# A change to a kernel

A Trainium2 kernel in Tile. Each change is traced through the code before it is run; then its result is given, and at the end why.

## The inputs

From the reference program:

~~~python
D_MODEL = 1024
BATCH = 1
SEQ = 256
DEPTH = 2
DEC_BATCH = 8
DEC_SEQ = 8
PAST_LEN = 2048
PAGE_SIZE = 128
N_MIXERS = 2
N_LAYERS_A = (DEPTH + 1) // 2
N_LAYERS_B = DEPTH // 2
EPS = 1e-6
D_A = 2 * D_MODEL
G_A = 8
DG_A = D_A // G_A
CHUNK_A = 128
H_B = 8
DK_B = D_MODEL // 8
DV_B = 2 * D_MODEL // H_B
D_B = H_B * DV_B
QK_B = 2 * H_B * DK_B
PROJ_B = QK_B + 2 * D_B + 2 * H_B
CONV_B = 4
CHUNK_B = 64
F_BIAS_INIT = 3.0
D_FF = 2816
CONV_F = 3
kernel_name = "hybrid_gmlp_mlstm_convffn_step"
_drawn_inputs = setup_inputs
def setup_inputs(seed: int = 0) -> dict:
    key = jax.random.key(seed)
    ks = jax.random.split(key, 32)
    def nrm(k, shape, scale):
        return jax.random.normal(k, shape, jnp.float32) * scale
    return {
        "x_prompt": nrm(ks[0], (BATCH, SEQ, D_MODEL), 1.0),
        "x_sample": nrm(ks[1], (DEC_BATCH, DEC_SEQ, D_MODEL), 1.0),
        "state_mlstm_C": nrm(ks[2], (N_LAYERS_B, DEC_BATCH, H_B, DK_B, DV_B), 0.1),
        "state_mlstm_n": nrm(ks[3], (N_LAYERS_B, DEC_BATCH, H_B, DK_B), 0.5),
        "state_mlstm_m": nrm(ks[4], (N_LAYERS_B, DEC_BATCH, H_B), 1.0),
        "state_mlstm_conv": nrm(ks[5], (N_LAYERS_B, DEC_BATCH, CONV_B - 1, QK_B), 1.0),
        "state_ffn_conv": nrm(ks[6], (DEPTH, DEC_BATCH, CONV_F - 1, D_FF), 1.0),
        "norm_mix_g": 1.0 + nrm(ks[7], (DEPTH, D_MODEL), 0.02),
        "norm_ffn_g": 1.0 + nrm(ks[8], (DEPTH, D_MODEL), 0.02),
        "final_norm_g": 1.0 + nrm(ks[9], (D_MODEL,), 0.02),
        "a_w_in": nrm(ks[10], (N_LAYERS_A, D_MODEL, 2 * D_A), D_MODEL ** -0.5),
        "a_ln_g": 1.0 + nrm(ks[11], (N_LAYERS_A, D_A), 0.02),
        "a_ln_b": nrm(ks[12], (N_LAYERS_A, D_A), 0.02),
        "a_w_s": nrm(ks[13], (N_LAYERS_A, G_A, CHUNK_A, CHUNK_A), CHUNK_A ** -0.5),
        "a_b_s": 1.0 + nrm(ks[14], (N_LAYERS_A, G_A, CHUNK_A), 0.1),
        "a_w_out": nrm(ks[15], (N_LAYERS_A, D_A, D_MODEL), D_A ** -0.5),
        "b_w_in": nrm(ks[16], (N_LAYERS_B, D_MODEL, PROJ_B), D_MODEL ** -0.5),
        "b_conv_w": nrm(ks[17], (N_LAYERS_B, CONV_B, QK_B), CONV_B ** -0.5),
        "b_conv_b": nrm(ks[18], (N_LAYERS_B, QK_B), 0.02),
        "b_bias_i": nrm(ks[19], (N_LAYERS_B, H_B), 0.1),
        "b_bias_f": F_BIAS_INIT + nrm(ks[20], (N_LAYERS_B, H_B), 0.5),
        "b_gn_g": 1.0 + nrm(ks[21], (N_LAYERS_B, D_B), 0.02),
        "b_w_out": nrm(ks[22], (N_LAYERS_B, D_B, D_MODEL), D_B ** -0.5),
        "f_w_up": nrm(ks[23], (DEPTH, D_MODEL, 2 * D_FF), D_MODEL ** -0.5),
        "f_conv_w": nrm(ks[24], (DEPTH, CONV_F, D_FF), CONV_F ** -0.5),
        "f_conv_b": nrm(ks[25], (DEPTH, D_FF), 0.02),
        "f_w_down": nrm(ks[26], (DEPTH, D_FF, D_MODEL), D_FF ** -0.5),
    }
def setup_inputs(seed=0):
    import zlib
    import numpy as np
    out = dict(_drawn_inputs(seed))
    spreads = {}
    factors = {'final_norm_g': 2.845, 'a_ln_g': 2.909, 'a_ln_b': 2.906, 'b_gn_g': 6.943, 'f_conv_b': 3.72}
    for name, (base, spread) in spreads.items():
        noise = np.random.default_rng([zlib.crc32(name.encode()), seed]).standard_normal(out[name].shape)
        drawn = base * np.exp(spread * noise) if base else spread * noise
        out[name] = __import__('jax').numpy.asarray(drawn.astype(out[name].dtype))
    for name, factor in factors.items():
        out[name] = (out[name] * factor).astype(out[name].dtype)
    return out
~~~

## The kernel

This version passes the check below. Parts that the changes do not touch are left out, as marked.

~~~python
from contextlib import ExitStack, contextmanager
import numpy as np
import concourse.bass as bass
import concourse.bacc as bacc
import concourse.tile as tile
from concourse import mybir
from concourse.bass_utils import run_bass_kernel_spmd
F32 = mybir.dt.float32
F32R = mybir.dt.float32r
I32 = mybir.dt.int32
AF = mybir.ActivationFunctionType
ALU = mybir.AluOpType
MULT, ADD, SUB, MAX = ALU.mult, ALU.add, ALU.subtract, ALU.max
P = 128
EPS = 1e-6
TINY = 1e-37
TP = 256
NB, NS = 8, 8
T = TP + NB * NS
D = 1024
KD = D // P
DA = 2048
KA = DA // P
NH = 8
DK = 128
DV = 256
DFF = 2816
KF = DFF // P
CW = DV + 2
V_MIX, V_FFN, V_FIN, V_GN, V_LG, V_LB, V_CB, V_FB, V_FW, V_CW = 0, 16, 32, 40, 56, 72, 88, 104, 148, 280
NVEC = V_CW + 64
class Net:
    def __init__(self, nc, tc, I, O):
        self.nc, self.tc, self.I, self.O = nc, tc, I, O
    def pin(self, ins):
        self.tc.keep_in_program_order(ins)
    def mm(self, out, lhsT, rhs, start, stop):
        self.pin(self.nc.tensor.matmul(out, lhsT, rhs, start=start, stop=stop))
    def tr(self, out, in_, ident):
        self.pin(self.nc.tensor.transpose(out, in_, ident))
    def tr_some(self, out, in_, ident):
        self.pin(self.nc.tensor.matmul(out, in_, ident, start=True, stop=True, is_transpose=True))
    def mm3(self, out, ah, al, bh, bl, start, stop):
        self.mm(out, ah, bh, start, False)
        self.mm(out, ah, bl, False, False)
        self.mm(out, al, bh, False, stop)
    def weights(self):
        I = self.I
        q = []
        def add(w, b, *groups, k0=0):
            for kn in groups:
                q.append((w, b, k0, kn))
                k0 += kn
# ... lines 54 to 62 left out
        def ffn(l):
            for b in range(2 * KF):
                add(I["f_up"][l], b, 8)
            k0 = 0
            for b in range(KD - 2 * l):
                add(I["f_dn"][l], b, 8, 7, 7)
                if l and b in self.KEEP:
                    add(I["f_dnl"], 0, self.KEEP[b], k0=k0)
                    k0 += self.KEEP[b]
            if l:
# ... lines 73 to 87 stand in the diff
        ffn(1)
        self.wq = q
# ... lines 90 to 98 stand in the diff
        if k0 == 0:
            return cut(self.xx, 0), cut(self.xx, 1024)
        if k0 == 4:
            return cut(self.xx, 2048), cut(self.xl, 0)
        return cut(self.xl, 1024), cut(self.xl, 1536)
    def prefetch(self, n, m):
        nc = self.nc
        while len(self.loaded) < min(n, len(self.wq)):
            w, b, k0, kn = self.wq[len(self.loaded)]
# ... lines 108 to 126 left out
                wh = self.wsp.tile([P, 8, P], F32R, tag="wh", name="wh")
                wl = self.wsp.tile([P, 8, P], F32R, tag="wl", name="wl")
# ... lines 129 to 141 left out
    def behind_split(self):
        with self.tc.issue_after(self.last_split.ins), self.tc.issue_after(self.last_low.ins):
            yield
    def take(self):
        i = self.used
        self.prefetch(i + 1 + self.AHEAD, i + 1 + self.SPLIT_AHEAD)
        self.used += 1
        wl = self.halved[i]
        self.halved[i] = None
        return wl, self.wq[i][3]
    def chunk(self, ps, rhs, first, last):
        (wh, wl), kn = self.take()
        self.rows(ps, wh, wl, kn, rhs, first, last)
    def rows(self, ps, wh, wl, kn, rhs, first, last):
        for k in range(kn):
            xh, xl = rhs(k)
# ... lines 158 to 160 left out
    def block(self, kt, rhs, ps=None):
        if ps is None:
            ps = self.psm.tile([P, 512], F32, tag="pm", name="pm")
        done = 0
        while done < kt:
            kn = self.wq[self.used][3]
            self.chunk(ps, lambda k: rhs(done + k), done == 0, done + kn == kt)
            done += kn
        return ps
# ... lines 170 to 188 left out
    def spread(x):
        return x.rearrange("p (g d s) -> p g d s", g=4, d=2)
    @staticmethod
    def twice(x):
        return x.rearrange("p (g s) -> p g s", g=4).unsqueeze(2).to_broadcast([P, 4, 2, 16])
    def tokens(self, a, t):
        return a[:, (0, P, T - P)[t]:(P, TP, T)[t]]
    def norm_cols(self, parts=None):
        nc = self.nc
        parts = parts or [self.acc]
        pc = self.psa.tile([P, 512], F32, tag="pa", name="pc")
        pv = pc[:, 0:6].rearrange("p (t e) -> p t e", e=2)
# ... lines 201 to 203 left out
        rc = self.tp.tile([P, 3], F32, tag="rc", name="rc", bufs=2)
        ms = self.tp.tile([P, 3], F32, tag="ms", name="ms", bufs=2)
        nc.vector.tensor_scalar(ms, pv[:, :, 0], 1.0 / D, EPS, op0=MULT, op1=ADD)
        nc.gpsimd.tensor_tensor(rc, ms, self.mhalf.to_broadcast([P, 3]), op=ALU.pow)
        self.rc = rc
    def norm_twice(self):
# ... lines 210 to 212 left out
        pc = self.psa.tile([P, 512], F32, tag="pa", name="pc2")
        self.mm(pc[:, 0:2], acc2, self.ones[:, :2], True, True)
        ms = self.tp.tile([P, 1], F32, tag="ms2", name="ms2", bufs=1)
        rc = self.tp.tile([P, 1], F32, tag="rc2", name="rc2", bufs=1)
        nc.vector.tensor_scalar(ms, pc[:, 0:1], 1.0 / D, EPS, op0=MULT, op1=ADD)
        nc.gpsimd.tensor_tensor(rc, ms, self.mhalf, op=ALU.pow)
        self.rc2 = rc
    def norm_row(self):
        nc = self.nc
        rc = self.tp.tile([P, 2, 3], F32R, tag="rc2h", name="rc_hl", bufs=1)
        self.split(rc[:, 0, :], rc[:, 1, :], self.rc)
        dg = self.tp.tile([P, 2, T], F32R, tag="dg", name="dg", bufs=1)
        rc = rc.bitcast(F32)
# ... lines 226 to 230 left out
        pb = self.psa.tile([P, 512], F32, tag="pa", name="pb")
# ... lines 232 to 242 left out
    def norm_root(self, ah, al):
        nc = self.nc
        pb = self.psa.tile([P, 512], F32, tag="pa", name="pb")
# ... lines 246 to 252 left out
        for _ in range(3):
# ... lines 254 to 258 left out
        nc, I = self.nc, self.I
# ... lines 260 to 263 left out
    def enter(self, m):
        self.norm_block(m, V_MIX)
        self.nc.gpsimd.tensor_copy(self.xx[:, m, T:], self.xl[:, m, TP:])
    def x_rhs(self, k):
        return self.xh[:, k, :], self.xl[:, k, :]
    def residual(self, m, ps):
        x = self.xT[:, m, :]
        self.nc.vector.tensor_tensor(x, ps[:, :T], x, op=ADD)
    def residual_norm(self, m, ps, gcol):
# ... lines 273 to 278 stand in the diff
    @contextmanager
    def behind(self, *done):
        with ExitStack() as held:
            for i in done:
                held.enter_context(self.tc.issue_after(i.ins))
            yield
    def layer_a(self):
        nc, tc, I, O = self.nc, self.tc, self.I, self.O
        with tc.tile_pool(name="ya", bufs=1) as yp, tc.tile_pool(name="la", bufs=1) as lp:
# ... lines 288 to 308 left out
                wh = self.wsp.tile([P, 8, P], F32R, tag="wh", name="wh")
                wl = self.wsp.tile([P, 8, P], F32R, tag="wl", name="wl")
# ... lines 311 to 313 left out
                    pr = self.psa.tile([P, 512], F32, tag="pa", name="pr")
# ... lines 315 to 319 left out
            def first_rows(k, pv, wh, wl):
                xs = self.xx[:, k, TP:TP + P]
                xh, xl = [[self.tokens(x[:, k, :], t) for t in range(2)] for x in (self.xh, self.xl)]
# ... lines 323 to 332 left out
            def columns(q, k, pv, wh, wl):
                if q == 0 and k < 2:
                    return first_rows(k, pv, wh, wl)
                xs = self.xx[:, k, TP:TP + P]
                for t in range(2):
                    xh, xl = self.tokens(self.xh[:, k, :], t), self.tokens(self.xl[:, k, :], t)
# ... lines 339 to 346 left out
            def v_gelu(q, pv):
                cs = slice(q * 512, (q + 1) * 512)
                r = slice(64, P)
                vs = lp.tile([P, 512], F32, tag="vs", name="vs", bufs=2)[r]
# ... lines 351 to 358 left out
            for q in range(4):
                pv = [self.psa.tile([P, 512], F32, tag="pa", name="pv") for _ in range(2)] + \
                    [self.psm.tile([P, 512], F32, tag="pm", name="pvs")]
# ... lines 362 to 384 left out
                waiting = pv
# ... lines 386 to 409 left out
            def mix(b):
                g = b // 2
                pm = self.psa.tile([P, 512], F32, tag="pa", name="pmix")
# ... lines 413 to 450 left out
    def ffn(self, l, gnext):
        nc, tc, I, O = self.nc, self.tc, self.I, self.O
        NPAD = 2 + TP + 10 * NB
        NC = NPAD - 2
        with tc.tile_pool(name=f"yf{l}", bufs=1) as yp, tc.tile_pool(name=f"lf{l}", bufs=1) as lp:
# ... lines 456 to 494 left out
            def blk(i, j):
                return self.block(KD, self.x_rhs, self.psa.tile([P, 512], F32, tag="pa", name="pm")
                                  if 3 <= 4 * i + j < 7 else None)
# ... lines 498 to 503 left out
                    p1 = self.psm.tile([P, 512], F32, tag="pm", name="pm")
# ... lines 505 to 519 left out
    def final(self, block, yh, yl, lp):
        nc, I, O = self.nc, self.I, self.O
        pts, rows = {}, []
# ... lines 523 to 532 left out
                pts[q] = [self.psa.tile([P, 512], F32, tag="pa", name="pyt") for _ in range(2)] + \
                    [self.psm.tile([P, 512], F32, tag="pm", name="pyt2")] if q else \
                    [self.psa.tile([P, 512], F32, tag="pa", name="pyt") for _ in range(3)]
# ... lines 536 to 548 left out
        rc = self.tp.tile([P, 3], F32, tag="rc", name="rcf", bufs=2)
# ... lines 550 to 554 left out
        def early(t):
            r, _ = span(t)
            y = lp.tile([P, D], F32, tag="yo", name="yo", bufs=3)[r]
            sq = lp.tile([P, 512], F32, tag="sq_f", name="sq_f", bufs=1)
            for q, n in ((0, 512), (1, 256)):
                z = pts[q][t][r, :n]
                nc.scalar.activation(sq[r, :n], z, AF.Square, scale=1.0 / 32, accum_out=ss[r, t, q:q + 1])
                nc.vector.tensor_tensor(y[:, 512 * q:512 * q + n], z, gB[r, 512 * q:512 * q + n], op=MULT)
            u, w = ms[r, t, 0:1], ms[r, t, 1:2]
            nc.vector.scalar_tensor_tensor(u, ss[r, t, 0:1], EPS, ss[r, t, 1:2], op0=ADD, op1=ADD)
            if t > 0:
                nc.gpsimd.tensor_tensor(w, u, self.mhalf[r], op=ALU.pow)
                nc.vector.scalar_tensor_tensor(vs[:, 0:1] if t == 2 else banks[t][:, TP - 1:TP], u, 32.0, w, op0=MULT, op1=MULT)
            ys[t] = y
        def own(k, t):
            a = banks[t][:, TP:]
            wh, wl = rows[k]
            first, last = k == 0, k == KF - 1
# ... lines 573 to 577 left out
            if t < 2:
                xh, xl = self.tokens(yh[:, k, :T], t), self.tokens(yl[:, k, :], t)
# ... lines 580 to 582 left out
            else:
                xs = yh[:, k, TP:TP + P]
# ... lines 585 to 607 left out
        banks = [self.psm.tile([P, 512], F32, tag="pm", name="py0")] + pts[1][1:]
        vs = lp.tile([P, TP + 1], F32, name="vs_f")[64:]
# ... lines 610 to 619 left out
    def layer_b(self):
        nc, tc, I, O = self.nc, self.tc, self.I, self.O
        mm, mm3 = self.mm, self.mm3
# ... lines 623 to 625 left out
        with ExitStack() as ctx:
# ... lines 627 to 632 left out
            colsT = lp.tile([P, 3, 96], F32, name="cols")
            mk = lp.tile([P, NB + 6], F32, name="mk")
            mxb = lp.tile([P, 64], F32, name="mxb")
            gm = lp.tile([P, 4, NH], F32, name="gm")
# ... lines 637 to 647 left out
            spread, twice = self.spread, self.twice
            def gates(rp):
# ... lines 650 to 663 left out
                def row(name, n=T):
                    return rp.tile([8, n], F32, name=name)
# ... lines 666 to 674 left out
                pg = self.psm.tile([P, 512], F32, tag="pm", name="pg")
# ... lines 676 to 682 left out
                p0 = self.psm.tile([P, 512], F32, tag="pm", name="pm")
# ... lines 684 to 710 left out
                nc.vector.tensor_tensor(wi[:, 64:72], m0, ML, op=SUB)
                nc.scalar.activation(Xf[:, T:392], wi, AF.Exp)
                nc.sync.dma_start(I["rows"][:, :392], Xf)
                nc.vector.tensor_scalar(gnh, self.vecs[:, V_GN:V_GN + 16], 0.5, None, op0=MULT)
                nc.vector.tensor_scalar(g[:, :TP], a[:, :TP], M[:, TP - 1:TP], None, op0=SUB)
                nc.vector.tensor_tensor(seg(g[:, TP:]), seg(a[:, TP:]), ML.unsqueeze(2).to_broadcast([8, NB, NS]), op=SUB)
                nc.scalar.activation(RS[32:40, 0:T], g, AF.Exp)
                nc.sync.dma_start(I["rows"][:, 392:], RS[32:40, TP:T])
                rows_in(0)
# ... lines 720 to 741 stand in the diff
                s = S[h]
                blk = j * NH + h
                pd = pads[(2 * h + j) % 3]
                ps_ = pd[:, 259:].rearrange("p (b e) -> p b e", e=11)
                nc.gpsimd.tensor_copy(ps_[:, :, 0:3], stt[:, blk, :].rearrange("p (b e) -> p b e", e=3))
                nc.vector.tensor_tensor(pd[:, 3:259], ps[:, :TP], self.rb[:, :TP], op=MULT)
                nc.vector.tensor_tensor(ps_[:, :, 3:11], seg(ps[:, TP:T]), seg(self.rb[:, TP:]), op=MULT)
                nc.gpsimd.tensor_copy(nst[:, blk, 0:24].rearrange("p (b e) -> p b e", e=3), ps_[:, :, 8:11])
                nc.gpsimd.tensor_copy(nst[:, blk, 24:27], pd[:, 256:259])
# ... lines 751 to 758 left out
                nc.vector.scalar_tensor_tensor(qs[:, :TP], th[:, :TP], 1.0, cv[:, :TP], op0=ADD, op1=MULT)
                tv, c_ = [x[:, 256:].rearrange("p (b e) -> p b e", e=11)[:, :, 3:11] for x in (th, cv)]
                s["conv"] = nc.vector.scalar_tensor_tensor(seg(qs[:, TP:T]), tv, 1.0, c_, op0=ADD, op1=MULT)
                nm = "kh" if j else "qh"
                n = P if j else TP
                hh = lp.tile([P, n], F32R, tag=nm, name=nm, bufs=1)
                ll = lp.tile([P, n], F32R, tag=nm + "l", name=nm + "l", bufs=1)
                if j:
                    s["ks"] = lp.tile([P, P], F32, tag="ks", name="ks", bufs=1)
# ... lines 768 to 788 stand in the diff
                    nc.scalar.copy(dec, pb[:, 384:392])
                Qd = Qz.rearrange("p (g i r) -> p g i r", g=4, i=2)[:, :, :, :NS]
                nc.vector.scalar_tensor_tensor(Qd, q[:, TP:T].rearrange("p (g i t) -> p g i t", g=4, i=2), 0.5,
                                               pb[:, T:384].rearrange("p (g i t) -> p g i t", g=4, i=2), op0=MULT, op1=MULT)
                w = hp.tile([P, 448], F32, tag="w", name="w", bufs=1)
                nc.vector.scalar_tensor_tensor(w[:, 384:], pb[:, TP:T], colsT[:, 2, h:h + 1], mxb, op0=SUB, op1=MAX)
                with self.behind(*([S[0]["decayed"]] if h == 1 else [])):
                    for (o, c0, t) in ((0, 0, 0), (TP, P, 1)):
                        nc.scalar.activation(w[:, o:o + TP - c0], pb[:, c0:TP], AF.Exp, scale=-1.0, bias=colsT[:, t, h:h + 1])
# ... lines 798 to 805 left out
                Ph = hp.tile([P, 384], F32R, tag="Ph", name="Ph", bufs=1)
                Pl = hp.tile([P, 384], F32R, tag="Pl", name="Pl", bufs=1)
# ... lines 808 to 811 left out
            def sums(h):
                s = S[h]
                if h:
                    nc.gpsimd.tensor_copy(decs[:, h, :], s["rows"][:, 384:392])
                nc.gpsimd.tensor_tensor(nk[:, h, :], s["k"][0][:, TP:T], s["rows"][:, 392:], op=MULT)
            def weigh(h):
                Ph, Pl, _ = S[h]["P"]
                Pf, Pr = S[h]["Pf"]
                self.split(Ph, Pl, Pf[:, :384])
                nc.scalar.activation(Pr, Pf[:, 384:], AF.Copy, scale=mk[:, NB + 5:NB + 6])
# ... lines 822 to 852 stand in the diff
                    nc.scalar.activation(kgh[:, t, :], src, AF.Copy, scale=g)
                    nc.vector.scalar_tensor_tensor(kgl[:, t, :], src, g, kgh[:, t, :].bitcast(F32), op0=MULT, op1=SUB)
                s["kg"] = (kgh, kgl, kz)
            def rows_in(h):
                S[h]["rows"] = lp.tile([P, 456], F32, tag="mb", name="mb", bufs=2)
                nc.sync.dma_start(S[h]["rows"], I["rows"][h:h + 1, :].to_broadcast([P, 456]))
            def state_in(h):
                S[h]["C"] = []
                for i in range(4):
                    C0 = lp.tile([P, 2, CW], F32, tag="C0", name="C0", bufs=8)
                    nc.sync.dma_start(C0, I["C0"][h, :, 2 * i:2 * i + 2, :])
                    S[h]["C"].append(C0)
            def inter(h):
                s = S[h]
                s["num2"] = self.psa.tile([P, 512], F32, tag="pa", name="num")
                for i in range(2):
                    for g in range(4):
                        mm(s["num2"][32 * g:32 * g + 32, :CW], Qz[:, 80 * g + 32 * i:80 * g + 32 * i + 32], s["C"][g][:, i, :],
                           i == 0, False)
            def state_sample(h):
                s = S[h]
                kz = s["kg"][2]
                s["pcs"] = [self.psa.tile([P, 512], F32, tag="pa", name="pcs") for _ in range(4)]
                for i in range(2):
# ... lines 877 to 883 stand in the diff
                for u in range(2):
                    b = 2 * g + u
                    s["decayed"] = nc.scalar.activation(C0[:, u, :DV], C0[:, u, :DV], AF.Copy, scale=dec[:, b:b + 1])
                nc.vector.tensor_tensor(C0[:, :, :DV], C0[:, :, :DV], pcs.rearrange("p (u v) -> p u v", u=2), op=ADD)
                nc.sync.dma_start(O["Cs"][h, :, 2 * g:2 * g + 2, :], C0[:, :, :DV])
# ... lines 889 to 903 stand in the diff
                num, mv, dn = s.pop("num"), mvs[h % 2], dns[h % 2]
                bst = hp.tile([P, 3, 6], F32, tag="bstat", name="bstat", bufs=1)
                for t in range(3):
                    nc.vector.bn_stats(bst[:, t, :], num[t][:, :DV])
                    nc.vector.bn_aggr(mv[:, t, :], bst[:, t:t + 1, :])
                    nc.scalar.activation(dn[:, t:t + 1], num[t][:, DV:DV + 1], AF.Abs)
                rd = hp.tile([P, 3], F32, tag="rd", name="rd", bufs=1)
                nc.vector.tensor_tensor(rd, dn, colsT[:, :, 64 + h], op=MAX)
                nc.vector.scalar_tensor_tensor(rd, rd, EPS, rd, op0=MULT, op1=MULT)
                nc.vector.scalar_tensor_tensor(rd, rd, TINY, mv[:, :, 1], op0=MAX, op1=ADD)
# ... lines 914 to 921 stand in the diff
                nb = hp.tile([P, 3], F32, tag="nb", name="nb", bufs=1)
                with self.behind(*([S[h + 1]["conv"]] if h + 1 < NH else [])):
                    s["nb"] = nc.vector.scalar_tensor_tensor(nb, mv[:, :, 0], -1.0, sl, op0=MULT, op1=MULT)
                for t in range(3):
                    nc.scalar.activation(hn[:, t, :], num[t][:, :DV], AF.Identity, scale=sl[:, t:t + 1], bias=nb[:, t:t + 1])
            def state_prompt(h):
                s = S[h]
# ... lines 929 to 935 stand in the diff
                nc.gpsimd.tensor_copy(nP[:, h:h + 1], Cp[:, DV:DV + 1])
            def o_epi(h, j, ps):
                o = lp.tile([P, T], F32, tag="ob", name="o_b", bufs=1)
                nc.vector.tensor_tensor(o, ps[:, :T], self.rb, op=MULT)
                th = lp.tile([P, T], F32, tag="tho", name="th_o", bufs=4)
                nc.scalar.activation(th, o, AF.Tanh, scale=0.5)
                S[h].setdefault("o", []).append(th)
            def finish(h):
                s = S[h]
                yh = hp.tile([P, 2, T], F32R, tag="yhb", name="yhb", bufs=6)
                yl = hp.tile([P, 2, T], F32R, tag="ylb", name="ylb", bufs=6)
                for e in range(2):
                    pt = self.psa.tile([P, 512], F32, tag="pa", name="phn")
                    for t in range(2):
                        self.tr(pt[:, t * P:(t + 1) * P], hn[:, t, e * P:(e + 1) * P], self.ident)
                    self.tr_some(pt[:, TP:384].rearrange("p (d g s) -> p d g s", d=2, g=4), hn[:, 2, e * P:(e + 1) * P],
                                 self.ident.rearrange("p (g d s) -> p d g s", g=4, d=2))
                    y = self.tp.tile([P, T], F32, tag="yf", name="y_b", bufs=2)
                    nc.vector.scalar_tensor_tensor(y, s["o"][e], 1.0, pt[:, :T], op0=ADD, op1=MULT)
                    g = gnh[:, 2 * h + e:2 * h + e + 1]
# ... lines 956 to 976 stand in the diff
                dns.append(hp.tile([P, 3], F32, name=f"dn{i}"))
                mvs.append(hp.tile([P, 3, 2], F32, name=f"mv{i}"))
            def blk():
                return self.block(KD, self.x_rhs)
            part, done = {}, {}
            def begin(m):
                part[m] = self.psm.tile([P, 512], F32, tag="pm", name="pm")
                n = self.wq[self.used][3]
                self.chunk(part[m], lambda k: Y[8 + k], True, False)
                done[m] = 8 + n
            def hand_over(h):
                inter(h)
                state_sample(h)
                for g in (0, 1):
                    state_out(h, g)
            def close(h):
                for g in (2, 3):
# ... lines 994 to 1080 stand in the diff
            begin(2)
            nc.gpsimd.tensor_tensor(nS, n0, decs, op=MULT)
            ns = lp.tile([P, NH, NB], F32, name="ns")
            with self.behind(S[h]["yl"]):
                nc.vector.tensor_reduce(ns, nk.rearrange("p h (b s) -> p h b s", s=NS), axis=mybir.AxisListType.X, op=ADD)
            nc.vector.scalar_tensor_tensor(nS, ns, 0.5 * KSC, nS, op0=MULT, op1=ADD)
# ... lines 1087 to 1102 left out
    def run(self):
        nc, tc, I, O = self.nc, self.tc, self.I, self.O
        with tc.tile_pool(name="const", bufs=1) as cp, tc.tile_pool(name="xp", bufs=1) as xp, \
                tc.tile_pool(name="wraw", bufs=4) as wraw, tc.tile_pool(name="wsp", bufs=3) as wsp, \
                tc.tile_pool(name="tp", bufs=2) as tp, \
                tc.tile_pool(name="psm", bufs=3, space=bass.MemoryType.PSUM) as psm, \
                tc.tile_pool(name="psa", bufs=5, space=bass.MemoryType.PSUM) as psa:
            self.wraw, self.wsp, self.tp, self.psm, self.psa = wraw, wsp, tp, psm, psa
            self.xv = xp.tile([P, 16 + KD * T], F32, name="xT")
            self.xT = self.xv[:, 16:].rearrange("p (k t) -> p k t", t=T)
# ... lines 1113 to 1118 stand in the diff
            self.mhalf = cp.tile([P, 1], F32, name="mhalf")
            self.weights()
            nc.vector.memset(self.mhalf, -0.5)
            warm = cp.tile([P, 1], F32, name="warm")
            nc.scalar.activation(warm, self.mhalf, AF.Gelu_apprx_tanh)
            nc.vector.memset(self.ones, 1.0)
            pw = psa.tile([P, 512], F32, tag="pa", name="pw")
# ... lines 1126 to 1135 left out
def _blocks(w, order=None):
# ... lines 1137 to 1141 left out
def _lay_out(i):
# ... lines 1143 to 1162 left out
    order = []
    for p in range(KF // 2):
        order += [2 * p, 2 * p + 1, KF + 2 * p, KF + 2 * p + 1]
    a["f_up"] = np.stack([_blocks(i["f_w_up"][l], order) for l in range(2)])
    a["f_dn"] = np.stack([_blocks(i["f_w_down"][l]) for l in range(2)])
    a["f_dnl"] = np.ascontiguousarray(
        i["f_w_down"][1][:, D - TP:].reshape(KF, P, 2, P).transpose(1, 0, 2, 3)).reshape(1, P, 2 * KF, P)
    a["gfin"] = i["final_norm_g"].reshape(1, D)
# ... lines 1171 to 1179 stand in the diff
        g[:, :, c + 32:c + 40] = w[:, 48 * P + 8:].reshape(KD, P, 8)
    a["b_wg"] = np.ascontiguousarray(g.transpose(1, 0, 2))[None]
    a["b_wo"] = _blocks(i["b_w_out"][0])
    a["b_if"] = np.zeros((40, 1 + NB), w.dtype)
    a["b_if"][:8] = np.concatenate([i["b_bias_i"].T, i["state_mlstm_m"][0].T], axis=1)
    a["b_if"][32:, 0] = i["b_bias_f"][0]
    a["b_state"] = np.ascontiguousarray(i["state_mlstm_conv"][0].reshape(24, 16, P).transpose(2, 1, 0))
# ... lines 1187 to 1214 left out
def kernel(**inputs):
    arrays = _lay_out({k: np.asarray(v) for k, v in inputs.items()})
    nc = bacc.Bacc("TRN2", target_bir_lowering=False, num_devices=1)
    I = {k: nc.dram_tensor("in_" + k, v.shape, F32, kind="ExternalInput").ap() for k, v in arrays.items()}
    O = {k: nc.dram_tensor("out_" + k, s, F32, kind="ExternalOutput").ap() for k, s in _OUTS.items()}
    I["rows"] = nc.dram_tensor("rows", (8, 456), F32, kind="Internal").ap()
# ... lines 1221 to 1235 left out
~~~

## The check

Each version is built for the chip and then run in the instruction-level simulator with its race detector on. The run must end, and the outputs must be finite and agree with the reference within bounds. A version can fail by a data race, a semaphore race, a deadlock, NaN or inf, wrong values, a read of memory that it has not written, or a refusal by the build. The simulator fills memory that was never written with NaN and refuses most reads of bytes that still belong to an earlier tile. Tile gives a tile its slot at its first write; tiles of one tag take their slots in the order in which the code first writes them, while other ready work may be reordered; a deadlock over slots is found when the kernel is built. The race detector takes semaphore waits and drains, with what follows from them, as order. Queue order serves between TensorE's matmuls and transposes, except in the row-tile case below; on another engine it does not order a compute instruction's write after an earlier compute instruction's read, whatever the distance. It also counts as data races, when nothing orders them, two engines on one PSUM bank and 32-partition quadrant, reads included; two matmuls from different row tiles of one tiling mode into one bank and quadrant; and two Pool instructions in which different Q7 cores both read or both write the same 16 partitions, the cores being counted from each operand's start partition. A wait on an engine's compute instruction covers its earlier compute instructions. Most reads of SBUF or PSUM bytes last written under another tensor's name are refused, padding included.

## Change 1, to the kernel above

~~~diff
--- before.py
+++ after.py
@@ -73,15 +73,20 @@
                 add(I["f_dnl"], 0, 4, 4, 4, k0=k0)
         ffn(0)
         add(I["b_wg"], 0, 8)
+        w = {}
         for h in range(NH):
-            for r in range(6):
-                if (h, r) == (NH - 1, 4):
-                    add(I["b_wo"], 0, 4, k0=8)
-                    add(I["b_wo"], 1, 6, k0=8)
-                add(I["b_win"], 6 * h + r, 8)
-                for b in self.EARLY_OUT.get((h, r), ()):
-                    add(I["b_wo"], b, 8)
-        add(I["b_wo"], 2, 6, k0=8)
+            for r, n in enumerate("qkot"):
+                w[n, h] = (I["b_win"], 4 * h + r, 8)
+        for p in range(NH // 2):
+            for c in range(4):
+                w["v", p, c] = (I["b_wv"], 4 * p + c, 2)
+        for m in range(KD):
+            w["y", m] = (I["b_wo"], m, 8)
+        for m in range(3):
+            w["z", m] = (I["b_wo"], m, (4, 6, 6)[m])
+        for x in self.order():
+            b = w[x]
+            add(*b, k0=8 * (x[0] == "z"))
         q.append((I["b_wo"], ((0, 12, 4), (1, 14, 2), (2, 14, 2)), 0, 8))
         for b in range(3, KD):
             add(I["b_wo"], b, 8, k0=8)
@@ -90,9 +95,21 @@
         self.loaded, self.halved, self.used = [], [], 0
     AHEAD, SPLIT_AHEAD = 4, 1
     KEEP = {2: 4, 3: 4, 4: 2}
-    EARLY_OUT = {(4, 5): (0, 1), (5, 3): (2,), (5, 5): (3, 4), (6, 3): (5,), (6, 5): (6, 7)}
+    @staticmethod
+    def order():
+        def values(p):
+            return [("v", p, c) for c in range(4)]
+        o = [("q", 0), ("k", 0), *values(0), ("o", 0), ("q", 1), ("k", 1), ("t", 0), ("o", 1), ("t", 1)]
+        for p in range(1, NH // 2):
+            a, b = 2 * p, 2 * p + 1
+            o += [("q", a), ("k", a), *values(p), ("o", a), ("q", b), ("k", b), ("t", a)]
+            if b < NH - 1:
+                o += [("o", b), ("t", b)]
+            if p == 2:
+                o += [("y", m) for m in range(4)]
+        return o + [("y", m) for m in range(4, 8)] + [("z", 0), ("o", 7), ("z", 1), ("t", 7), ("z", 2)]
     def wide(self, w):
-        return 4 if w is self.I["a_wv"] or w is self.I["a_wv0"] else 2 if w is self.I["f_dnl"] else 1
+        return 4 if w is self.I["a_wv"] or w is self.I["b_wv"] or w is self.I["a_wv0"] else 2 if w is self.I["f_dnl"] else 1
     def room(self, k0, n):
         def cut(x, c):
             return x.rearrange("p k c -> p (k c)")[:, c:c + n * P].rearrange("p (k c) -> p k c", c=P)
@@ -273,6 +290,11 @@
         self.residual(m, ps)
         self.norm_block(m, gcol)
         self.square_block(m)
+        if gcol == V_MIX + 8:
+            rows = self.xs[:, m, :].rearrange("p (j g d s) -> p j d g s", j=2, g=4, d=2)
+            xh, xl = [x[:, m, TP:].rearrange("p (g s) -> p g s", g=4) for x in (self.xh, self.xl)]
+            self.nc.gpsimd.tensor_copy(rows[:, :, 0], xh.unsqueeze(1).to_broadcast([P, 2, 4, 16]))
+            self.nc.gpsimd.tensor_copy(rows[:, 0, 1], xl)
     def split(self, yh, yl, y):
         return (self.nc.scalar.copy(yh, y),
                 self.nc.vector.tensor_tensor(yl, y, yh.bitcast(F32), op=SUB))
@@ -720,22 +742,23 @@
                 rows_in(1)
                 nc.scalar.activation(RS[64:72, 0:T], m, AF.Exp, scale=-1.0)
                 nc.vector.tensor_copy(spread(RS2), twice(RS[:, TP:T]))
-                v_epi(0, 0, self.block(KD, self.x_rhs))
-                v_epi(0, 1, self.block(KD, self.x_rhs))
+                for c in range(4):
+                    values(0, c)
                 o_epi(0, 0, self.block(KD, self.x_rhs))
-                o_epi(0, 1, self.block(KD, self.x_rhs))
-                ps = self.block(KD, self.x_rhs)
+                v_out(0)
                 pb = self.psa.tile([P, 512], F32, tag="pa", name="pMb")
                 mm(pb[:, :392], first, Xz, True, True)
                 S[0]["spread"] = pb
                 pt = self.psa.tile([P, 512], F32, tag="pa", name="pt")
                 for t in range(3):
                     self.tr(pt[:, t * P:(t + 1) * P], RS[:, t * P:(t + 1) * P] if t < 2 else RS2, self.ident)
+                products(0)
+                turn(0)
                 nc.vector.tensor_copy(colsT, pt[:, :384].rearrange("p (t e) -> p t e", e=P)[:, :, :96])
                 nc.vector.tensor_scalar(colsT[:, :, 32:40], colsT[:, :, 32:40], 0.5 * KSC, None, op0=MULT)
                 for i in range(4):
-                    nc.vector.tensor_scalar(gm[:, i, :], colsT[:, 2, 32:40], mk[:, NB + 1 + i:NB + 2 + i], None, op0=MULT)
-                return ps
+                    chosen = nc.vector.tensor_scalar(gm[:, i, :], colsT[:, 2, 32:40], mk[:, NB + 1 + i:NB + 2 + i], None, op0=MULT)
+                return chosen
             S = [dict() for _ in range(NH)]
             Y = {}
             def qk_epi(h, j, ps):
@@ -768,21 +791,71 @@
                     nc.scalar.copy(spread(s["ks"]), twice(qs[:, TP:T]))
                 s["halves"] = self.split(hh, ll, qs[:, :n])
                 s["qk"[j]] = (qs, hh, ll)
-            def v_epi(h, j, ps):
-                vT = lp.tile([P, 384], F32, tag="vT", name="vTb", bufs=2)
-                nc.scalar.copy(vT[:, :TP], ps[:, :TP])
-                nc.scalar.copy(spread(vT[:, TP:]), twice(ps[:, TP:T]))
-                S[h].setdefault("vT", []).append(vT)
-            def scores(h):
+            def values(p, c):
+                s = S[2 * p]
+                if c == 0:
+                    s["pv"] = [self.psa.tile([P, 512], F32, tag="pa", name="pv") for _ in range(2)] + \
+                        [self.psm.tile([P, 512], F32, tag="pm", name="pvs")]
+                pv = s["pv"]
+                (wh, wl), kn = self.take()
+                wh, wl = [x.rearrange("p (k e) c -> p k (e c)", e=4) for x in (wh, wl)]
+                def prompt(t, i):
+                    k = kn * c + i
+                    xh, xl = self.tokens(self.xh[:, k, :], t), self.tokens(self.xl[:, k, :], t)
+                    mm(pv[t], xh, wh[:, i, :], k == 0, False)
+                    mm(pv[t], xl, wh[:, i, :], False, False)
+                    mm(pv[t], xh, wl[:, i, :], False, k == KD - 1)
+                def sample(i):
+                    k = kn * c + i
+                    mm(pv[2], self.xs[:, k, :P], wh[:, i, :], k == 0, False)
+                    mm(pv[2], self.xs[:, k, P:], wl[:, i, :], False, k == KD - 1)
+                if c == KD // kn - 1:
+                    for i in range(kn):
+                        sample(i)
+                    for t in range(2):
+                        for i in range(kn):
+                            prompt(t, i)
+                else:
+                    for i in range(kn):
+                        for t in range(2):
+                            prompt(t, i)
+                        sample(i)
+            def v_out(p):
+                pv = S[2 * p].pop("pv")
+                vs = lp.tile([P, 512], F32, tag="vs", name="vs_b", bufs=2)
+                vx = lp.tile([P, 512], F32, tag="vs", name="vx_b", bufs=2)
+                nc.vector.stream_shuffle(vx, pv[2], [(i + 16) % 32 for i in range(32)])
+                nc.vector.tensor_tensor(vs, vx, pv[2], op=ADD)
+                for t in (2, 0, 1):
+                    src = (vs if t == 2 else pv[t]).rearrange("p (e v) -> p e v", e=2)
+                    sc = self.rc[:, t:t + 1] if t < 2 else self.rc2
+                    hi, lo = vh[:, t, :, :DV], vl[:, t, :, :DV]
+                    s = S[2 * p]
+                    s["vh"] = nc.scalar.activation(hi, src, AF.Copy, scale=sc)
+                    s["vl"] = nc.vector.scalar_tensor_tensor(lo, src, sc, hi.bitcast(F32), op0=MULT, op1=SUB)
+            def of(v, h):
+                return v[:, :, h % 2, :]
+            def products(h):
                 s = S[h]
                 q, qh, ql = s["q"]
                 k, kh, kl = s["k"]
-                rows = s["rows"]
-                pb = s.get("spread", rows)
-                sc = self.psa.tile([P, 512], F32, tag="pa", name="psc")
+                s["sc"] = sc = self.psa.tile([P, 512], F32, tag="pa", name="psc")
                 mm3(sc[:, :TP], kh, kl, qh, ql, True, True)
                 mm(sc[:, TP:384], k[:, P:TP], q[:, P:TP], True, True)
                 mm(sc[:, 384:448], s["ks"], q[:, TP:T], True, True)
+            def turn(h):
+                s = S[h]
+                ks = s["k"][0]
+                s["pk"] = pk = self.psm.tile([P, 512], F32, tag="pm", name="pk")
+                for t in range(3):
+                    self.tr(pk[:, t * P:(t + 1) * P], ks[:, t * P:(t + 1) * P] if t < 2 else s["ks"], self.ident)
+            def scores(h):
+                s = S[h]
+                q, rows = s["q"][0], s["rows"]
+                pb = s.get("spread", rows)
+                if h:
+                    products(h)
+                sc = s["sc"]
                 dec = rows[:, 384:392]
                 if h == 0:
                     dec = decs[:, 0, :]
@@ -822,31 +895,18 @@
                 nc.vector.scalar_tensor_tensor(spread(Ps)[:, :, 0, :], Pf[:, 384:].rearrange("p (g s) -> p g s", g=4),
                                                mk[:, NB:NB + 1], Pr.bitcast(F32).rearrange("p (g s) -> p g s", g=4),
                                                op0=MULT, op1=ADD)
-            def v_nat(h):
-                s = S[h]
-                pv = [self.psa.tile([P, 512], F32, tag="pa", name="pv") for _ in range(2)]
-                dsts = [pv[t // 2][:, (t % 2) * DV:] for t in range(3)]
-                for t in range(3):
-                    for e in range(2):
-                        self.tr(dsts[t][:, e * P:(e + 1) * P], s["vT"][e][:, t * P:(t + 1) * P], self.ident)
-                for t in (2, 0, 1):
-                    dst = dsts[t]
-                    sc = self.rc[:, t:t + 1] if t < 2 else self.rc2
-                    s["vh"] = nc.scalar.activation(vh[:, t, :DV], dst[:, :DV], AF.Copy, scale=sc)
-                    s["vl"] = nc.vector.scalar_tensor_tensor(vl[:, t, :DV], dst[:, :DV], sc, vh[:, t, :DV].bitcast(F32), op0=MULT, op1=SUB)
-            def k_nat(h, bank=None):
-                s = S[h]
-                ks = s["k"][0]
-                pk = bank or self.psa.tile([P, 512], F32, tag="pa", name="pk")
-                for t in range(3):
-                    self.tr(pk[:, t * P:(t + 1) * P], ks[:, t * P:(t + 1) * P] if t < 2 else s["ks"], self.ident)
+            def k_nat(h):
+                s = S[h]
+                if h:
+                    turn(h)
+                pk = s["pk"]
                 kgh = hp.tile([P, 2, P], F32R, tag="kgh", name="kgh", bufs=1)
                 kgl = hp.tile([P, 2, P], F32R, tag="kgl", name="kgl", bufs=1)
                 kz = hp.tile([P, 2, P], F32R, tag="kz", name="kz", bufs=1)
                 src = pk[:, 2 * P:3 * P]
                 for i in range(2):
                     nc.scalar.activation(kz[:, i, :], src, AF.Copy, scale=gm[:, i, h:h + 1])
-                    nc.vector.scalar_tensor_tensor(kz[:, i, :], src, gm[:, 2 + i, h:h + 1], kz[:, i, :].bitcast(F32), op0=MULT, op1=ADD)
+                    s["kz"] = nc.vector.scalar_tensor_tensor(kz[:, i, :], src, gm[:, 2 + i, h:h + 1], kz[:, i, :].bitcast(F32), op0=MULT, op1=ADD)
                 for t in range(2):
                     g = colsT[:, t, 32 + h:33 + h]
                     src = pk[:, t * P:(t + 1) * P]
@@ -877,7 +937,7 @@
                     for v in (vh, vl):
                         for g in range(4):
                             r = slice(32 * g, 32 * g + 32)
-                            mm(s["pcs"][g][:, i * DV:(i + 1) * DV], kz[r, i, :], v[r, 2, :DV], v is vh, v is vl)
+                            mm(s["pcs"][g][:, i * DV:(i + 1) * DV], kz[r, i, :], of(v, h)[r, 2, :DV], v is vh, v is vl)
             def state_out(h, g):
                 s = S[h]
                 dec, C0, pcs = s["P"][2], s["C"][g], s["pcs"][g]
@@ -889,15 +949,16 @@
             def numer(h):
                 s = S[h]
                 Ph, Pl, dec = s["P"]
+                xh, xl = of(vh, h), of(vl, h)
                 num = [self.psa.tile([P, 512], F32, tag="pa", name="num") for _ in range(2)] + [s["num2"]]
                 d = num[2][:, :CW]
-                mm(d, Ps, vh[:, 2, :], False, False)
-                mm(d, Ps, vl[:, 2, :], False, True)
+                mm(d, Ps, xh[:, 2, :], False, False)
+                mm(d, Ps, xl[:, 2, :], False, True)
                 d = num[0][:, :CW]
-                mm3(d, Ph[:, 0:P], Pl[:, 0:P], vh[:, 0, :], vl[:, 0, :], True, True)
+                mm3(d, Ph[:, 0:P], Pl[:, 0:P], xh[:, 0, :], xl[:, 0, :], True, True)
                 d = num[1][:, :CW]
-                mm3(d, Ph[:, P:TP], Pl[:, P:TP], vh[:, 0, :], vl[:, 0, :], True, False)
-                mm3(d, Ph[:, TP:384], Pl[:, TP:384], vh[:, 1, :], vl[:, 1, :], False, True)
+                mm3(d, Ph[:, P:TP], Pl[:, P:TP], xh[:, 0, :], xl[:, 0, :], True, False)
+                mm3(d, Ph[:, TP:384], Pl[:, TP:384], xh[:, 1, :], xl[:, 1, :], False, True)
                 s["num"] = num
             def stats(h):
                 s = S[h]
@@ -914,8 +975,7 @@
                 sl = hp.tile([P, 3], F32, tag="sl", name="sl", bufs=1)
                 nc.gpsimd.tensor_tensor(sl, rd, self.mhalf.to_broadcast([P, 3]), op=ALU.pow)
                 s["sl"] = num, mv, sl
-                if h:
-                    scaled(h)
+                scaled(h)
             def scaled(h):
                 s = S[h]
                 num, mv, sl = s.pop("sl")
@@ -929,7 +989,7 @@
                 kgh, kgl, kz = s["kg"]
                 pc = self.psa.tile([P, 512], F32, tag="pa", name="pCp")
                 for t in range(2):
-                    mm3(pc[:, :CW], kgh[:, t, :], kgl[:, t, :], vh[:, t, :], vl[:, t, :], t == 0, t == 1)
+                    mm3(pc[:, :CW], kgh[:, t, :], kgl[:, t, :], of(vh, h)[:, t, :], of(vl, h)[:, t, :], t == 0, t == 1)
                 Cp = hp.tile([P, CW], F32, tag="Cp", name="Cp", bufs=1)
                 nc.scalar.copy(Cp, pc[:, :CW])
                 nc.sync.dma_start(O["Cp"][h], Cp[:, :DV])
@@ -956,21 +1016,20 @@
                     nc.scalar.activation(yh[:, e, :], y, AF.Copy, scale=g)
                     s["yl"] = nc.vector.scalar_tensor_tensor(yl[:, e, :], y, g, yh[:, e, :].bitcast(F32), op0=MULT, op1=SUB)
                     Y[2 * h + e] = (yh[:, e, :], yl[:, e, :])
-            def early(h, r):
-                for m in self.EARLY_OUT.get((h, r), ()):
-                    self.residual(m, self.block(8, lambda k: Y[k]))
+            def out(m):
+                self.residual(m, self.block(8, lambda k: Y[k]))
+            vh = lp.tile([P, 3, 2, CW], F32R, name="vh")
+            vl = lp.tile([P, 3, 2, CW], F32R, name="vl")
+            nc.gpsimd.memset(vh[:, :, :, DV:DV + 1].bitcast(F32), 1.0)
+            nc.gpsimd.memset(vh[:, :, :, DV + 1:].bitcast(F32), 0.0)
+            nc.gpsimd.memset(vl[:, :, :, DV:].bitcast(F32), 0.0)
             with tc.tile_pool(name="rows", bufs=1) as rp:
-                second = gates(rp)
+                chosen = gates(rp)
             hp = ctx.enter_context(tc.tile_pool(name="hb", bufs=1))
-            vh = hp.tile([P, 3, CW], F32R, name="vh")
-            vl = hp.tile([P, 3, CW], F32R, name="vl")
             Qz = hp.tile([P, 4 * 80], F32, name="Qz")
             Ps = hp.tile([P, P], F32R, name="Ps")
             hn = hp.tile([P, 3, DV], F32, name="hn")
             nc.gpsimd.memset(Ps.bitcast(F32), 0.0)
-            nc.gpsimd.memset(vh[:, :, DV:DV + 1].bitcast(F32), 1.0)
-            nc.gpsimd.memset(vh[:, :, DV + 1:].bitcast(F32), 0.0)
-            nc.gpsimd.memset(vl[:, :, DV:].bitcast(F32), 0.0)
             nc.gpsimd.memset(Qz, 0.0)
             dns, mvs = [], []
             for i in range(2):
@@ -994,87 +1053,87 @@
                     state_out(h, g)
                 numer(h)
                 state_prompt(h)
-            scores(0)
-            k_nat(0, self.psm.tile([P, 512], F32, tag="pm", name="pk"))
-            v_nat(0)
-            with self.behind(S[0]["vl"]):
-                weigh(0)
-            for h in range(1, NH):
-                last = h == NH - 1
-                if h == 1:
-                    ps = second
+            def first_of(p):
+                h = 2 * p
+                ps = blk()
+                close(h - 1)
+                qk_epi(h, 0, ps)
+                ps = blk()
+                qk_epi(h, 1, ps)
+                state_in(h)
+                values(p, 0)
+                stats(h - 1)
+                rows_in(h + 1)
+                values(p, 1)
+                values(p, 2)
+                scores(h)
+                weigh(h)
+                k_nat(h)
+                finish(h - 1)
+                values(p, 3)
+                v_out(p)
+                ps = blk()
+                o_epi(h, 0, ps)
+                hand_over(h)
+            def second_of(p):
+                h = 2 * p + 1
+                if p == 0:
+                    with self.behind(chosen):
+                        self.prefetch(0, self.used + 2)
+                ps = blk()
+                if p == 0:
+                    hand_over(h - 1)
                 else:
-                    with self.behind(*([S[1]["decayed"]] if h == 2 else [])):
-                        ps = blk()
                     close(h - 1)
                 qk_epi(h, 0, ps)
-                early(h, 0)
                 ps = blk()
-                if h == 1:
-                    hand_over(0)
-                    with self.behind(S[0]["masked"]):
-                        sums(0)
+                if p == 0:
+                    close(h - 1)
                 qk_epi(h, 1, ps)
-                early(h, 1)
                 state_in(h)
                 ps = blk()
-                if h == 1:
-                    close(0)
+                o_epi(h - 1, 1, ps)
+                stats(h - 1)
+                if h < NH - 1:
+                    rows_in(h + 1)
+                if h < NH - 1:
+                    ps = blk()
+                    o_epi(h, 0, ps)
                 else:
-                    with self.behind_split():
-                        stats(h - 1)
-                if not last:
-                    rows_in(h + 1)
-                v_epi(h, 0, ps)
-                early(h, 2)
-                if h == 1:
-                    stats(0)
-                with self.behind(S[h]["halves"][1]):
-                    self.prefetch(0, self.used + 2)
-                with self.behind(*S[h]["halves"]):
+                    for m in (4, 5):
+                        out(m)
+                scores(h)
+                weigh(h)
+                k_nat(h)
+                if h == NH - 1:
+                    for m in (6, 7):
+                        out(m)
+                finish(h - 1)
+                if h < NH - 1:
                     ps = blk()
-                if h == 1:
-                    with self.behind_split():
-                        scaled(0)
-                v_epi(h, 1, ps)
-                scores(h)
-                if last:
-                    finish(h - 1)
-                weigh(h)
-                k_nat(h, self.psm.tile([P, 512], F32, tag="pm", name="pk"))
-                if 1 < h and not last:
-                    finish(h - 1)
-                if h > 1:
-                    v_nat(h)
-                early(h, 3)
-                if last:
-                    begin(0)
-                else:
-                    with self.behind(*([S[0]["nb"]] if h == 1 else [])):
-                        ps = blk()
-                    o_epi(h, 0, ps)
-                if h > 1:
-                    early(h, 4)
-                if h == 1:
-                    v_nat(h)
-                    finish(0)
-                if not last:
-                    with self.behind(S[h]["vh"], S[h]["vl"]):
-                        ps = blk()
-                    if h == 1:
-                        hand_over(h)
                     o_epi(h, 1, ps)
-                    if h > 1:
-                        hand_over(h)
-                early(h, 5)
+                    if p == 2:
+                        for m in range(4):
+                            out(m)
+                    hand_over(h)
+            scores(0)
+            k_nat(0)
+            with self.behind(S[0]["kz"]):
+                weigh(0)
+            sums(0)
+            for p in range(NH // 2):
+                if p:
+                    first_of(p)
+                second_of(p)
             nc.sync.dma_start(O["b_state"], nst)
             h = NH - 1
-            begin(1)
+            begin(0)
             inter(h)
             numer(h)
             ps = blk()
             stats(h)
             o_epi(h, 0, ps)
+            begin(1)
             state_prompt(h)
             o_epi(h, 1, blk())
             finish(h)
@@ -1113,6 +1172,8 @@
             self.xx = xp.tile([P, KD, TP + P], F32R, name="xh")
             self.xh = self.xx[:, :, :T]
             self.xl = xp.tile([P, KD, T], F32R, name="xl")
+            self.xs = xp.tile([P, KD, 2 * P], F32R, name="xs")
+            nc.gpsimd.memset(self.xs.bitcast(F32), 0.0)
             self.vecs = cp.tile([P, NVEC], F32, name="vecs")
             self.ident = cp.tile([P, P], F32, name="ident")
             self.ones = cp.tile([P, P], F32, name="ones")
@@ -1171,9 +1232,11 @@
     a["f_state"] = np.ascontiguousarray(i["state_ffn_conv"].reshape(2, 16, KF, P).transpose(0, 3, 2, 1))
     order = []
     for h in range(NH):
-        order += [h, NH + h, 16 + 2 * h, 17 + 2 * h, 32 + 2 * h, 33 + 2 * h]
+        order += [h, NH + h, 32 + 2 * h, 33 + 2 * h]
     w = i["b_w_in"][0]
     a["b_win"] = _blocks(w[:, :48 * P], order)
+    a["b_wv"] = np.ascontiguousarray(
+        w[:, 16 * P:32 * P].reshape(4, 2, P, 4, 4, P).transpose(3, 0, 2, 1, 4, 5)).reshape(16, P, 8, P)
     g = np.zeros((KD, P, P), w.dtype)
     for c in (0, 64):
         g[:, :, c:c + 8] = w[:, 48 * P:48 * P + 8].reshape(KD, P, 8)
~~~

### Trace

1. The diff, hunk by hunk.
 - `weights`: the layer B queue comes from `order()`. `b_wv` chunks have kn = 2; the `y` and `z` entries replace `EARLY_OUT`.
 - `wide`: returns 4 for `b_wv`.
 - `residual_norm`: at `V_MIX + 8`, two Pool copies fill `xs`.
 - `gates`: values, `v_out(0)`, `products(0)`, `turn(0)`; returns `chosen`.
 - `values`/`v_out`: two `pa` banks and one `pm` bank per head pair, tag `vs` (bufs 2), and `vh`/`vl` as [P,3,2,CW].
 - `scores`/`k_nat` are split into `products` and `turn`; `v_nat` and `v_epi` go.
 - `state_sample`, `numer` and `state_prompt` read `of(v, h)`. `stats` always calls `scaled`.
 - `vh`/`vl` move from `hp` to `lp`. The head loop becomes `first_of`/`second_of`.
 - `run`: `xs` [P,8,256] F32R plus a memset. `_lay_out`: a shorter `b_win` and a new `b_wv`.

2. Does the weight queue match consumption? `order()` gives q0 k0 v0×4 o0 q1 k1 t0 o1 t1.
 - `gates` takes q0 and k0 before the printed part (the old queue also began q, k, and `scores(0)` needs both). It then takes four values and o0.
 - `second_of(0)` takes q1, k1, then t0 (`o_epi(h - 1, 1, ps)`), o1, t1.
 - Middle trip p=2: q4 k4 v×4 o4, then q5 k5 t4 o5 t5, then `out(0..3)` for y0 to y3. The queue has the same.
 - p=3: q6 k6 v×4 o6, q7 k7 t6. `out(4)` and `out(5)` come before `scores`, `out(6)` and `out(7)` after `k_nat`. Then `begin(0)`=z0, o7, `begin(1)`=z1, t7, `begin(2)`=z2. It matches.
 - `z` has kn 4, 6, 6 from k0=8, so the rests start at 12, 14, 14, as in `((0, 12, 4), (1, 14, 2), (2, 14, 2))`.

3. Are the layouts right? `order += [h, NH + h, 32 + 2 * h, 33 + 2 * h]` makes 4h+r = q, k, o, t. `b_wv` reshapes rows as (c, i, P) and columns as (pair, e, P). After the transpose, block 4p+c is [P, (i e), P]. `values` reads `"p (k e) c -> p k (e c)"`, e=4, with k = 2c+i. Its 512 columns are heads 2p and 2p+1, and `v_out` splits them by `e=2`. The body of `_blocks` is left out; that it accepts 32 of 48 indices is not printed.

4. Does `xs` hold what the sample product needs? Its 256 columns are (j g d s). `rows[:, :, 0]` puts xh at d=0 for both j, and `rows[:, 0, 1]` puts xl at j=0, d=1. The j=1, d=1 columns stay zero from the memset.
 - `xs[:, k, :P]` times `wh` gives xh·wh at d=0 and xl·wh at d=1. `xs[:, k, P:]` times `wl` adds xh·wl at d=0 and 0 at d=1.
 - Rotating 16 rows within each 32 and adding gives the full sum in both halves. That is the layout `twice`/`spread` made before, and the direction of a rotation by 16 of 32 does not matter.
 - Every byte is written under the name `xs` before a read. Both Pool copies and the memset start at partition 0, so each core stays on its own 16 partitions.

5. Are the new instructions legal? `stream_shuffle` reads one PSUM bank in F32 and writes SBUF. The add takes one PSUM input, `pv[2]`, and SBUF `vx`, within the Trainium skill's PSUM limit of one PSUM tensor input per Vector instruction. In `v_out` the low half takes PSUM `src` (or SBUF `vs`) with SBUF `hi`, and all start at partition 0. Pool touches only SBUF. The matmul outputs are [P,512] fp32, exactly one bank.

6. Could `pa` (5 slots) close a cycle?
 - In `gates`: pv×2 end at `v_out(0)`; then pMb, pt, psc make at most five. `hand_over(0)` needs num2 and four pcs. By then pMb and psc have been read by `scores(0)` and pt by `colsT`, all before it.
 - Middle, `first_of(1)`: `close(1)` retires the pcs, writes num×2 beside num2, then pCp. `values(1, 0)` writes two pv: 3+2 = 5 after the `Cp` copy frees pCp.
 - `stats(1)` precedes `scores(2)`, and now runs `scaled(1)`, so num goes before psc is needed. phn reuses those slots. pv ends at `v_out(1)`, before `hand_over(2)` takes five.
 - `second_of`: num×3 with no pv, so there is room.
 - Last: after `close(6)` and `stats(6)`, head 7 takes num×3, then pCp, then phn.

7. `pm` (3 slots): pvs is held over `values`, with pk and one block beside it, and pk is read in `k_nat` before o's block. `gates` writes pvs, o0 and pk; o0 and pvs are consumed there, and pk in `k_nat(0)`, before q1's block. At the end, begin(0), o7, begin(1), t7, begin(2): each o block is evacuated by `o_epi` before the third `begin` needs its slot. No cycle.

8. Do the ordering edges point backwards? `scaled(h)` waits on `S[h + 1]["conv"]`. `stats(0)` follows `qk_epi(1, 1, ps)`, and `stats(h - 1)` in `first_of` follows `qk_epi(h, 1, ps)`; head 7 has no edge. `chosen` depends on `pt`, transposed before q1's block, so the held split cannot wait on q1. `S[0]["kz"]` is set in `k_nat(0)`, before `weigh(0)`.

9. Are single-buffered tiles overwritten too early?
 - `vh` is rewritten by `v_out(p)`, after `close(2p-1)` traced `numer` and `state_prompt` and the earlier `hand_over` traced `state_sample`. Tile generates the waits.
 - `Ps`, `Ph`, `kgh`, `kz` and `Qz` of head h follow the reads of h−1 in `close` or `hand_over`.
 - `ks`, `qh` and `kh` are read by `products`/`turn` before the next `qk_epi`.
 - `rows` (bufs 2): `rows_in(h + 1)` reuses head h−1's tile after `close(h - 1)` has used its `dec`.
 - `yhb` (bufs 6): `finish(6)` needs head 0's slot, and `out(6)` and `out(7)` come before it. `tho` (bufs 4): at most o, t of one head and o of the next before a `finish`.

10. Does `vh` have unwritten columns? `DV` and `DV + 1` are memset before `gates`, and `:DV` is written by `v_out(0)` before `state_sample(0)`. The move to `lp` keeps it alive when `rows` closes. `of` picks h % 2 and leaves 258 contiguous elements.

11. Space: `xs` adds 8192 bytes for the whole run. In layer B `vh`/`vl` add 12384 to `lp` and drop 6192 from `hp`, and `vs` (4096) replaces `vT` (3072). That is about 15 KiB more per partition. Many tiles are left out, so the total cannot be formed; this risk stays open.

12. Weighing: no printed line fails. The riskiest new access is the rewrite of the shared `vh`/`vl` at `v_out(p)`; `close(h - 1)` at the head of `first_of` closes it, ahead of any value write. The next risk is a build refusal over space, which the printed lines do not show. A pass is forecast.

Verdict before the run: it passes the check (chance of passing: 77 in 100).

### Result

The version passed the check.

## Why change 1 passed

A near version produced NaN or inf:

~~~text
NonfiniteError: dt.float32@xT_76_set+16:[[2576, 128], [1, 320]]_acted has 5120 nonfinite elements, 12.5%
~~~

From that version to this one:

~~~diff
--- before.py
+++ after.py
@@ -976,6 +976,5 @@
                 nc.gpsimd.tensor_tensor(sl, rd, self.mhalf.to_broadcast([P, 3]), op=ALU.pow)
                 s["sl"] = num, mv, sl
-                if h:
-                    scaled(h)
+                scaled(h)
             def scaled(h):
                 s = S[h]
~~~

The change could most easily have broken at `hn` of head 0. The old loop skipped head 0 in `stats` with `if h:` and called `scaled(0)` itself, after head 1's fourth block. The new `second_of` calls only `stats(h - 1)` and then `finish(h - 1)`.

`scaled` is the printed writer of `hn[:, t, :]`, and `finish` transposes `hn`. Without the guard, `scaled(h)` runs for every head. For head 0 that is after `qk_epi(1, 1, ps)`, which sets the `S[1]["conv"]` it waits on, and before `finish(0)`.

The near version differs only by keeping `if h:`. There `S[0]["sl"]` is never taken up, and `finish(0)` is traced before `scaled(1)` first writes `hn`. So the transposes of `finish(0)` read bytes that no instruction has yet written as `hn`.

Those values likely reach `Y[0]` and `Y[1]`, and through `out(m)` the residual `xT`; the message reports its 5120 nonfinite elements under `xT_76_set+16:[[2576, 128], [1, 320]]_acted`. The message names `xT`, not `hn`, so the path is likely rather than shown, and why only 12.5% are nonfinite is not explained.

The other orders also hold: the weight queue matches the blocks taken, and `close(h - 1)` precedes the rewrite of `vh` and `vl`.

On a chip. No chip run of this version is shown, and a pass in the simulator leaves that open.

The trace in hindsight. The forecast was right. Steps 2 to 9 carried it, but step 12 named `vh`/`vl` as the riskiest access, and no step asked who writes `hn` for head 0. Step 1 noted that `stats` always calls `scaled`, and step 8 checked its wait for head 0, which comes close.

Step 6 is false in "and now runs `scaled(1)`": `if h:` already let head 1 through, and the call that is new inside `stats` is `scaled(0)`. Step 1 is false for the `z` entries: they replace the three `add` calls for blocks 0 to 2 of `b_wo` at `k0=8`, and only the `y` entries replace `EARLY_OUT`.

The result settles the open space total of step 11 and the doubt about `_blocks` in step 3, both of which rested on left-out lines.

To carry over. When a rewritten loop drops a special call for its first trip, check that the general path's guard no longer skips that trip, by finding the first write of each tile that the trip reads.
